# A change to a kernel

A Trainium2 kernel in raw Bass. Each change is traced through the code before it is run; then its result is given, and at the end why.

## The inputs

From the reference program:

~~~python
D_MODEL = 1024
BATCH = 1
SEQ = 512
DEPTH = 1
D_MIX = D_MODEL
GLA_HEADS = 4
GLA_DV = D_MIX // 2 // GLA_HEADS
GLA_DK = GLA_DV // 2
GLA_LOWRANK = 16
GLA_TAU = 16.0
GLA_CHUNK = 64
SWA_HEADS = 8
SWA_KV_HEADS = 2
SWA_HD = (D_MIX - GLA_HEADS * GLA_DV) // SWA_HEADS
SWA_WINDOW = 128
D_FF = 2816
CONV_K = 3
EPS = 1e-6
GLA_Q = GLA_HEADS * GLA_DK
GLA_K = GLA_HEADS * GLA_DK
GLA_V = GLA_HEADS * GLA_DV
GLA_R = GLA_HEADS * GLA_DV
SWA_Q = SWA_HEADS * SWA_HD
SWA_K = SWA_KV_HEADS * SWA_HD
SWA_V = SWA_KV_HEADS * SWA_HD
SPLITS = (GLA_Q, GLA_K, GLA_V, GLA_R, GLA_LOWRANK, SWA_Q, SWA_K, SWA_V)
P_IN = sum(SPLITS)
DEPTH_2 = 2
N_MIXERS = 3
HEAD_DIM = 64
BLOCK = 128
D_FF_2 = 4 * D_MODEL
A_HEADS = D_MODEL // HEAD_DIM
A_GROUPS = ((128, 1, 6), (512, 4, 5), (2048, 16, 5))
B_HEADS = D_MODEL // (2 * HEAD_DIM)
C_HEADS = D_MODEL // HEAD_DIM
C_KV_HEADS = 4
C_GROUP = C_HEADS // C_KV_HEADS
GRID_W = 64
ROPE_THETA = 10000.0
AXIS_ROPE_DIM = HEAD_DIM // 2
def setup_inputs(seed=0):
    out = dict(first_inputs(seed))
    for name, value in second_inputs(seed + 1).items():
        if name != "x":
            out[name + "_2"] = value
    return out
def setup_inputs(seed=0):
    import zlib
    import numpy as np
    out = dict(_drawn_inputs(seed))
    spreads = {}
    factors = {'mix_norm': 3.506,
     'b_alpha': 3.941,
     'gla_norm': 7.061,
     'q_norm': 8.0,
     'k_norm': 8.0,
     'sinks': 17.351,
     'ffn_norm': 4.826,
     'conv_b': 4.433,
     'norm_mix_g_2': 5.208,
     'norm_final_g_2': 8.303,
     'b_lambda_2': 4.96,
     'b_subln_g_2': 64.0,
     'norm_mlp_g_2': 8.0}
    for name, (base, spread) in spreads.items():
        noise = np.random.default_rng([zlib.crc32(name.encode()), seed]).standard_normal(out[name].shape)
        drawn = base * np.exp(spread * noise) if base else spread * noise
        out[name] = __import__('jax').numpy.asarray(drawn.astype(out[name].dtype))
    for name, factor in factors.items():
        out[name] = (out[name] * factor).astype(out[name].dtype)
    return out
~~~

## The kernel

This version passes the check below. Parts that the changes do not touch are left out, as marked.

~~~python
import math
from contextlib import ExitStack
import numpy as np
import concourse.bass as bass
from concourse import mybir
F32 = mybir.dt.float32
F32R = mybir.dt.float32r
ALU = mybir.AluOpType
ACT = mybir.ActivationFunctionType
P = 128
S = 512
D = 1024
KD = D // P
# ... lines 14 to 29 left out
OUT_DVE = 6
# ... lines 31 to 142 left out
def program(nc, x_in, params, consts, buckets, swa_table, weights, pairs, tables, out):
    with ExitStack() as ctx:
        def sb(name, shape, dt=F32):
            return ctx.enter_context(nc.sbuf_tensor(name, shape, dt))
        def sem(name):
            return ctx.enter_context(nc.semaphore(name))
# ... lines 149 to 158 left out
        with nc.sbuf_tensor("y", [P, 2, KD, HS], F32) as y:
            pass
        with nc.sbuf_tensor("xn_raw", [P, 2 * KD, S], F32) as xn_raw:
            pass
        xn_hi = sb("xn_hi", [P, KD, S], F32R)
        xn_lo = sb("xn_lo", [P, KD, S], F32R)
        stage = sb("stage", [P, 2, KD, P])
        w_hi = sb("w_hi", [P, 2, KD, P], F32R)
        w_lo = sb("w_lo", [P, 2, KD, P], F32R)
        with nc.sbuf_tensor("ff_space", [P, 2 * KD, S], F32) as early_space:
            with nc.sbuf_tensor("z", [P, N_IN, S], F32) as z, nc.sbuf_tensor("qkv", [P, 2, 3, S], F32) as qkv, \
                    nc.sbuf_tensor("prob", [P, 2, 2, S], F32) as prob, \
                    nc.sbuf_tensor("v_tok", [P, 2, 2, NQ, P], F32) as v_tok:
                pass
        with nc.sbuf_tensor("arena_raw", [P, 2 * NF1, S], F32) as arena_raw:
            pass
        arena = sb("arena", [P, 2 * NF1, S], F32R)
        v_split = sb("v_split", [P, 2, 2, NQ, P], F32R)
        with nc.sbuf_tensor("bias_slots", [P, 7, S], F32R) as bias_slots:
            pass
        bias = sb("bias", [P, 2, 2, EXT])
        tmp = sb("tmp", [P, 4, S])
        rstd = sb("rstd", [P, S])
        with nc.sbuf_tensor("rstd_slot", [P, S], F32R) as rstd_slot:
            pass
        rstd_h = sb("rstd_h", [P, S])
        con = sb("con", [P, N_CON])
        sm = sb("sm", [P, 2, 8])
        rc = sb("rc", [P, 2, 8])
        es = sb("es", [P, 2, 8])
        lhe = sb("lhe", [P, 2, NQ, 6])
        par = sb("par", [P, N_PAR])
        mean_r = sb("mean_r", [P, P], F32R)
# ... lines 192 to 197 stand in the diff
        up_slots += [v_split[:, a, b].rearrange("p t f -> p (t f)") for a in range(2) for b in range(2)]
        up_slots += [xn_hi[:, 0], xn_hi[:, 1]]
        up_hi = {k: up_slots[2 * i] for i, k in enumerate(SLOT_ORDER)}
        up_lo = {k: up_slots[2 * i + 1] for i, k in enumerate(SLOT_ORDER)}
        def up_raw(q, r):
            if q % 2:
                return stage[:, r].rearrange("p k c -> p (k c)")
            blocks = xn_raw[:, KD + 2 * r:KD + 2 * r + 2] if q else arena_raw[:, 12 + 2 * r:14 + 2 * r]
            return blocks.rearrange("p k s -> p (k s)")
        def up_s3(q):
            return xn_raw[:, 3 - q % 2] if q else arena_raw[:, 10]
        def up_s4(q):
            return xn_raw[:, 4] if q else arena_raw[:, 11]
        p1_copy, u2_copy, u3_copy = rstd[:, 0:HS], rstd[:, HS:S], xn_raw[:, 7, 0:HS]
        f1 = [arena_raw[:, f] for f in range(N_IN_ARENA)] + [xn_raw[:, k] for k in (12, 13, 14, 15, 5, 6)]
        f1_hi = [(w_hi, w_lo)[f // 2 % 2][:, f // 4].rearrange("p (a k) c -> p a (k c)", a=2)[:, f % 2] for f in range(N_EARLY)]
        f1_hi += [bias_slots[:, f - N_EARLY] for f in range(N_EARLY, NF_PLAIN - 1)]
        f1_hi.append(rstd_slot[:])
        f1_lo = [arena[:, f] for f in range(N_EARLY)] + [xn_hi[:, k] for k in (0, 1, 2, 3, 4, 7)] + [xn_lo[:, k] for k in range(2)]
        def down_home(j):
            if j < KD:
                a = N_IN_ARENA + 4 * F_FREE[j % 2]
                return arena[:, a:a + 2], arena[:, a + 2:a + 4]
            if j == KD:
                return arena[:, 20:22], arena[:, 22:24]
            return [v_split[:, a].rearrange("p b t f -> p b (t f)") for a in range(2)]
        def down_hi(t):
            j = t - T_DOWN1
            return w_hi[:, t % 2] if j >= KD + 2 else down_home(j)[0].rearrange("p a (c f) -> p (a c) f", f=P)
        def down_lo(t):
            j = t - T_DOWN1
            return w_lo[:, t % 2] if j >= KD + 2 else down_home(j)[1].rearrange("p a (c f) -> p (a c) f", f=P)
# ... lines 230 to 241 left out
        quad_in = [[prob[:, r].rearrange("p h s -> p (h s)") for r in range(2)],
                   [stage[:, r].rearrange("p k c -> p (k c)") for r in range(2)]]
# ... lines 244 to 247 left out
        FC_LO = 24
        fc_hi = arena[:, 0:14].rearrange("p k s -> p (k s)").rearrange("p (i c s) -> p i c s", i=4, c=7)
        fc_lo = arena[:, FC_LO:FC_LO + 14].rearrange("p k s -> p (k s)").rearrange("p (i c s) -> p i c s", i=4, c=7)
        flat_tmp = tmp[:].rearrange("p a s -> p (a s)")
        outer_sums = flat_tmp[:, 5 * HS:8 * HS].rearrange("p (c s) -> p c s", c=3)[:, 0:3:2]
        oT = z[:, 0:KD, :]
        pT = z[:, KD:2 * KD, :].rearrange("p (h k) s -> p h k s", h=2)
        banks = [ctx.enter_context(nc.psum_tensor(f"bank{i}", [P, S], F32)) for i in range(8)]
        G = banks[0:2]
        SC = banks[2:4]
        TR = banks[4:6]
        OB = banks[6]
        MB = banks[7]
        END_MEAN = (MB, OB)
        R1, R2, R5 = SC, TR[0][:, 0:HS], MB[:, 0:HS]
        SUM_X, SUM_Y = TR[1], OB
        ROOT, T12, B12 = MB, OB, TR[0][:, 0:HS]
        def up_bank(i, p_):
            if i < N_PLAIN:
                return banks[2 * ((N_PLAIN - 1 - i) % 2) + p_]
            return (G, (SUM_X, SUM_Y))[i == NF1 - 1][p_]
        def pcol(name, a=0, b=None):
            s, e = _cols[name]
            return par[:, s + a:(e if b is None else s + b)]
        def ccol(name):
            s, e = _ccols[name]
            return con[:, s:e]
        ident = ccol("ident")
        par_in = sem("par_in")
        con_in, buckets_in = sem("con_in"), sem("buckets_in")
# ... lines 278 to 283 stand in the diff
        tile_done = sem("tile_done")
        evac = [sem(f"evac{i}") for i in range(2)]
        x_in_done = [sem(f"x_in{i}") for i in range(len(X_PARTS))]
        const_ready, acc_zero = sem("const_ready"), sem("acc_zero")
        sq_ready, acc_done, ss_done = sem("sq_ready"), sem("acc_done"), sem("ss_done")
        rstd_ready = sem("rstd_ready")
        glr_made = sem("glr_made")
        glr_done, glr_parts, gate_in = sem("glr_done"), sem("glr_parts"), sem("gate_in")
        gate_abs, gate_log = sem("gate_abs"), sem("gate_log")
        decay_sum, decay_exp, decay_diff, key_exp = sem("decay_sum"), sem("decay_exp"), sem("decay_diff"), sem("key_exp")
        gla_keys = sem("gla_keys")
        turned_in, turned_out = sem("turned_in"), sem("turned_out")
        state_in, state_out = sem("state_in"), sem("state_out")
        gla_a, gla_masked, gla_o, gla_sq, gla_ss = sem("gla_a"), sem("gla_masked"), sem("gla_o"), sem("gla_sq"), sem("gla_ss")
        gla_r, swn_r, post_r = sem("gla_r"), sem("swn_r"), sem("post_r")
        gla_t, gla_hi, gla_lo = sem("gla_t"), sem("gla_hi"), sem("gla_lo")
        gla_last_lo = sem("gla_last_lo")
        gla_queries, gla_x_ready = sem("gla_queries"), sem("gla_x_ready")
        swn_sq, swn_ss, swn_done = sem("swn_sq"), sem("swn_ss"), sem("swn_done")
        swn_hi, swn_lo = sem("swn_hi"), sem("swn_lo")
        gv_sum, gv_steps, gv_ready = sem("gv_sum"), sem("gv_steps"), sem("gv_ready")
        sig_done, gla_ln = sem("sig_done"), sem("gla_ln")
        swa_hi, swa_lo = sem("swa_hi"), sem("swa_lo")
        conv_0, conv_1, conv_2, silu_done, f_made = sem("conv_0"), sem("conv_1"), sem("conv_2"), sem("silu_done"), sem("f_made")
        ffh_ready, ff_ready = sem("ffh_ready"), sem("ff_ready")
        up_moved = sem("up_moved")
        factor_made, factor_low = sem("factor_made"), sem("factor_low")
        out_half = sem("out_half")
        tab_mm, tab_sb, tables_saved = sem("tab_mm"), sem("tab_sb"), sem("tables_saved")
        lam_steps = sem("lam_steps")
# ... lines 314 to 319 left out
        scaled_out, final_ready, final_pool = sem("scaled_out"), sem("final_ready"), sem("final_pool")
# ... lines 321 to 329 left out
        out_sent = sem("out_sent")
# ... lines 331 to 334 left out
        def link(key, eng, ins):
            at[key] += 1
            ins.then_inc(chains[key], 1)
# ... lines 338 to 409 left out
        def _(sp):
            def load(m, p_, first=False):
                if not first:
                    sp.wait_ge(lo_ready, 2 * m + p_ - 1)
                if isinstance(m, int):
                    src = weights[2 * m + p_]
                else:
                    src = weights[bass.ds(2 * m + p_, 1)].rearrange("o p c -> (o p) c")
                sp.dma_start(stage[:, p_].rearrange("p k c -> p (k c)"), src).then_inc(stage_full[p_], 16)
            def loads(t0, t1):
                with sp.Fori(t0 // 2, t1 // 2) as m:
                    for p_ in range(2):
                        load(m, p_)
            def quad_load(q, r):
                if q >= 2:
                    sp.wait_ge(slot_low, UP_LOWS + 5 * (q - 2) + (LO_POOL[HI_S4] if r == 0 else LO_POOL[HI_A22]))
                sp.dma_start(quad_in[q % 2][r], pairs[2 * (Q_UP + q) + r]).then_inc(quad_full[q % 2], 16)
            def mlp2_loads(l):
                for n in range(N_CH):
                    t = T_MLP2[l] + KD * n
                    q = quad_at(l, n)
                    if n:
                        for r in range(2):
                            quad_load(q, r)
                        sp.wait_ge(slot_low, UP_LOWS + 5 * q)
                        loads(t, t + 2)
                    loads(t + 2, t + 4)
                    if n == 0:
                        sp.wait_ge(xn_ready, KD * (4 + 2 * l))
                        for r in range(2):
                            quad_load(q, r)
                    loads(t + 4, t + 8)
                    for r in range(2):
                        sp.wait_ge(lo_ready, t + KD - 1 + r)
                        quad_load(q + 1, r)
                    for j in range(2, QUADS):
                        for r in range(2):
                            quad_load(q + j, r)
                if l == 0:
                    sp.wait_ge(slot_low, UP_LOWS + 5 * quad_at(1, 0))
            def bias_load(core, table, p, q_, used):
                if used is not None:
                    sp.wait_ge(core.maxed, used)
                if core is swa:
                    sp.dma_start(swa_bias[:, q_], table[p]).then_inc(bias_in[q_], 16)
                elif core is dil and not near(p):
                    sp.dma_start(bias[:, q_, :, 3 * P:4 * P], toeplitz(tables[2], p)).then_inc(bias_in[q_], 16)
                else:
                    sp.dma_start(bias[:, q_], toeplitz(table, p)).then_inc(bias_in[q_], 16)
            def x_load(i):
                a, b = X_PARTS[i]
                sp.dma_start(x_space[:, X_AT + a * S:X_AT + b * S], x_in[:, X_AT + a * S:X_AT + b * S]).then_inc(x_in_done[i], 16)
            def first_slab():
                sp.dma_start(stage[:, 0, 0:4].rearrange("p k c -> p (k c)"), weights[0][:, 0:4 * P]).then_inc(first_half, 16)
            first_slab()
            x_load(1)
            x_load(2)
            sp.dma_start(stage[:, 1].rearrange("p k c -> p (k c)"), weights[1]).then_inc(stage_full[1], 16)
            x_load(3)
# ... lines 469 to 476 stand in the diff
            bias_load(swa, swa_table, 2, 0, 8)
            loads(12, 16)
            bias_load(swa, swa_table, 3, 1, 16)
            loads(16, T_MLP1)
            sp.wait_ge(swa.maxed, 8 * 4)
            sp.wait_ge(gla_o, 2)
            sp.dma_start(flat_bias[:, 2 * S:4 * S], buckets).then_inc(buckets_in, 16)
            loads(T_MLP1, T_MLP1 + 4)
            sp.wait_ge(tab_sb, 2)
            for l in range(2):
                for b in range(2):
                    sp.dma_start(tables[l][:, b * S:(b + 1) * S], table_sb[l][32 * b:32 * b + 16]).then_inc(tables_saved, 16)
            sp.dma_start(tables[2], table_sb[0][64:80, 0:256]).then_inc(tables_saved, 16)
            def up_load(q):
                if q == 1:
                    sp.wait_ge(lo_ready, T_DOWN1)
                elif q >= 2:
                    sp.wait_ge(slot_low, UP_LOW_AT[HI_A22, q - 2])
                if q == 2:
                    sp.wait_ge(tile_done, T_DOWN1)
                for r in range(2):
                    sp.dma_start(up_raw(q, r), pairs[2 * q + r]).then_inc(quad_full[q % 2], 16)
            loads(T_MLP1 + 4, T_MLP1 + 8)
            up_load(0)
            loads(T_MLP1 + 8, T_DOWN1)
            for q in range(1, Q_UP):
                up_load(q)
            sp.wait_ge(slot_low, UP_LOW_AT[HI_A22, Q_UP - 1 - (Q_UP % 2)])
            loads(T_DOWN1, T_DOWN1 + KD + 4)
            sp.wait_ge(tile_done, T_DOWN1 + KD)
            for r in range(2):
                quad_load(0, r)
            loads(T_DOWN1 + KD + 4, T_QKV[0])
            for r in range(2):
                sp.wait_ge(lo_ready, T_QKV[0] - 1 + r)
                quad_load(1, r)
            for j in range(2, QUADS):
                for r in range(2):
                    quad_load(j, r)
            sp.wait_ge(tables_saved, 80)
            sp.wait_ge(tile_done, T_QKV[0])
            for p in range(2):
                bias_load(dil, tables[0], p, p, None)
            sp.wait_ge(slot_low, UP_LOWS + 5 * QUADS)
            for l, core in enumerate((dil, dif)):
                T = T_QKV[l]
                loads(T, T + 2)
                if l == 1:
                    sp.wait_ge(dil.maxed, 8 * PAIRS)
                    for p in range(2):
                        bias_load(core, tables[l], p, p, None)
                loads(T + 2, T + 8)
                for p in range(1, PAIRS - 1):
                    bias_load(core, tables[l], p + 1, (p + 1) % 2, 8 * p)
                    a = 3 * p + 5 if l == 1 or p <= NEAR else 2 * p + 8
                    for t in range(T + a, T + a + (3 if l == 1 or p < NEAR else 2)):
                        load(t // 2, t % 2)
                if l == 0:
                    loads(T + 2 * PAIRS + 6, T_MLP2[0] + 2)
# ... lines 536 to 545 stand in the diff
            def split_lo(m, p_):
                pool.wait_ge(hi_ready, 2 * m + p_ + 1)
# ... lines 548 to 554 stand in the diff
                for k in (4 * half, 4 * half + 2):
                    ins = nc.gpsimd.tensor_tensor(w_lo[:, t, k:k + 2], stage[:, t, k:k + 2],
                                                  w_hi[:, t, k:k + 2].bitcast(F32), ALU.subtract)
                if half:
                    ins.then_inc(lo_ready, 1)
            def gla_low(i):
                pool.wait_ge(gla_hi, i + 1)
                nc.gpsimd.tensor_tensor(ff_lo[:, HEAD_AT[i]], gla_x[i], ff_hi[:, HEAD_AT[i]].bitcast(F32),
                                        ALU.subtract).then_inc(gla_lo, 1)
            def swn_low(i):
                pool.wait_ge(swn_hi, i + 1)
                if i:
                    pool.wait_ge(swn_ss, i)
                nc.gpsimd.tensor_tensor(swn_split[:, 1], tmp[:, i % 2], swn_split[:, 0].bitcast(F32),
                                        ALU.subtract).then_inc(swn_lo, 1)
            for t in range(2, T_OUT + 3):
                if t == 7:
                    swn_low(1)
                split_lo(t // 2, t % 2)
                if t - 1 in SUMS_AT and t != 7:
                    swn_low(SUMS_AT.index(t - 1))
            gla_low(0)
            gla_low(1)
            split_lo(T_OUT // 2 + 1, 1)
            split_lo(T_OUT // 2 + 2, 0)
            split_lo(T_OUT // 2 + 2, 1)
            def split_los(t0, t1):
                with pool.Fori(t0 // 2, t1 // 2) as m:
                    for p_ in range(2):
                        split_lo(m, p_)
# ... lines 585 to 640 left out
            def up_low(k, q):
                a1, a2 = up_raw(q, 0), up_raw(q, 1)
                raw = {HI_A11: a1[:, 0:S], HI_A12: a1[:, S:], HI_A22: a2[:, S:], HI_S3: up_s3(q), HI_S4: up_s4(q)}[k]
                pool.wait_ge(slot_high, UP_HIGH_AT[k, q])
                nc.gpsimd.tensor_tensor(up_lo[k], raw, up_hi[k].bitcast(F32), ALU.subtract).then_inc(slot_low, 1)
# ... lines 646 to 649 left out
            def down_low(t):
                for k in range(0, KD if t >= T_DOWN1 + KD else N_EARLY, KD // 4):
                    ks = slice(k, k + KD // 4)
                    ins = nc.gpsimd.tensor_tensor(down_lo(t)[:, ks], stage[:, t % 2, ks], down_hi(t)[:, ks].bitcast(F32), ALU.subtract)
                ins.then_inc(lo_ready, 1)
            def down_split_lo(t):
                pool.wait_ge(hi_ready, t + 1)
# ... lines 657 to 735 left out
            for h in range(2):
# ... lines 737 to 739 left out
                for k in range(OUT_DVE, KD):
                    yk = y[:, 1 - h, k]
                    nc.gpsimd.tensor_tensor(yk, yk, rstd[:, cols], ALU.mult).then_inc(final_pool, 1)
        @block.tensor
        def _(pe):
            skip = [0]
            def tile(m, p_, hi, lo, nk=KD, ready=None, late=None, inside=None, at=3):
                pe.wait_ge(hi_ready, 2 * m + p_ + 1)
                if not (isinstance(m, int) and m == 0):
# ... lines 749 to 752 left out
                def highs(ks, first):
                    for k in ks:
# ... lines 755 to 758 left out
                        pe.matmul(G[p_][:], w_hi[:, p_, k], hi[:, k], start=(first and k == ks[0]), stop=False)
                        mm = pe.matmul(G[p_][:], w_hi[:, p_, k], lo[:, k], start=False, stop=False)
                    return mm
                def lows(ks, last):
                    for k in ks:
                        mm = pe.matmul(G[p_][:], w_lo[:, p_, k], hi[:, k], start=False, stop=(last and k == ks[-1]))
                    return mm
                if inside is not None:
# ... lines 767 to 769 left out
                    pe.wait_ge(lo_ready, 2 * m + p_ + 1)
                    lows(ks, True).then_inc(tile_done, 1)
                elif ready is None and late is None:
                    highs(ks, True).then_inc(hi_free, 1)
                    pe.wait_ge(lo_ready, 2 * m + p_ + 1)
                    lows(ks, True).then_inc(tile_done, 1)
                else:
                    highs(ks[:-1], True)
                    pe.wait_ge(lo_ready, 2 * m + p_ + 1)
# ... lines 779 to 781 left out
            def part(t, hi, lo, ks, first=False, last=False):
                m, p_ = t // 2, t % 2
                if first:
                    pe.wait_ge(hi_ready, t + 1)
                    pe.wait_ge(lo_ready, t + 1)
                    pe.wait_ge(evac[p_], m - skip[0])
                for k in ks:
                    pe.matmul(G[p_][:], w_hi[:, p_, k], hi[:, k], start=(first and k == ks[0]), stop=False)
                    mm = pe.matmul(G[p_][:], w_hi[:, p_, k], lo[:, k], start=False, stop=False)
                if last:
                    mm.then_inc(hi_free, 1)
                for k in ks:
                    mm = pe.matmul(G[p_][:], w_lo[:, p_, k], hi[:, k], start=False, stop=(last and k == ks[-1]))
# ... lines 795 to 818 left out
            def dense(T, t, a, b):
                E, p_ = T // 2 - skip[0], t % 2
                for i in range(a, b):
                    k = i // 2 if i < 2 * KD else i - 2 * KD
                    if i == 0:
                        pe.wait_ge(hi_ready, T + t + 1)
                        pe.wait_ge(evac[p_], E + t // 2)
                    if i == 2 * KD:
                        pe.wait_ge(lo_ready, T + t + 1)
                    mm = pe.matmul(G[p_][:], (w_hi if i < 2 * KD else w_lo)[:, p_, k],
# ... lines 829 to 833 left out
            def out_part(T, E, d, half, ks=None):
# ... lines 835 to 838 left out
                if first:
                    pe.wait_ge(hi_ready, t + 1)
                    pe.wait_ge(evac[dd], E + k0 + d // 2)
                for k in ks:
                    w = w_hi[:, p_, 4 * dd + k - k0]
# ... lines 844 to 847 left out
                pe.wait_ge(lo_ready, t + 1)
                for k in ks:
                    mm = pe.matmul(G[dd][:], w_lo[:, p_, 4 * dd + k - k0], ff_hi[:, k], start=False, stop=(k == k0 + 3))
# ... lines 851 to 965 left out
            def gv_tile(j):
# ... lines 967 to 969 left out
                for kk in range(2):
                    k = 2 * j + kk
                    pe.wait_ge(*((first_hi, 1) if k == 0 else (hi_ready, j + 1)))
                    w = w_hi[:, p_, slabs[kk]].rearrange("p k c -> p (k c)")
# ... lines 974 to 980 left out
                pe.wait_ge(lo_ready, j + 1)
                for kk in range(2):
                    k = 2 * j + kk
                    w = w_lo[:, p_, slabs[kk]].rearrange("p k c -> p (k c)")
# ... lines 985 to 1081 left out
            def up_tile(i, p_):
                m, u = T_MLP1 // 2 + i, up_bank(i, p_)
                pe.wait_ge(hi_ready, 2 * m + p_ + 1)
                if i >= 2:
                    pe.wait_ge(conv_2, 2 * (i - 2) + p_ + 1)
                for k in range(KD):
                    if i == p_ == 0:
                        pe.wait_ge(xn_ready, KD + k + 1)
                    pe.matmul(u[:], w_hi[:, p_, k], xn_hi[:, k], start=(k == 0), stop=False)
                    mm = pe.matmul(u[:], w_hi[:, p_, k], xn_lo[:, k], start=False, stop=False)
                mm.then_inc(hi_free, 1)
                pe.wait_ge(lo_ready, 2 * m + p_ + 1)
                for k in range(KD):
                    mm = pe.matmul(u[:], w_lo[:, p_, k], xn_hi[:, k], start=False, stop=(k == KD - 1))
# ... lines 1096 to 1154 left out
            def down_tile(j):
# ... lines 1156 to 1161 left out
                pe.wait_ge(hi_ready, t + 1)
# ... lines 1163 to 1170 left out
                pe.wait_ge(lo_ready, t + 1)
# ... lines 1172 to 1521 left out
                turn_p(p, 3)
                out_first(4)
                value(p)
                out_first(5)
                out_part(T + 3 * PAIRS, E + 12, 6, 0, [0, 1])
                head_norm(p)
                out_part(T + 3 * PAIRS, E + 12, 6, 0, [2, 3])
                out_first(7)
                pe.wait_ge(post_lo, 2 * PAIRS - 1)
                out_part(T + 3 * PAIRS, E + 12, 0, 1, [4, 5, 6])
                out_part(T + 3 * PAIRS, E + 12, 1, 1, [4, 5])
                pe.wait_ge(post_lo, 2 * PAIRS)
                out_part(T + 3 * PAIRS, E + 12, 0, 1, [7])
                out_part(T + 3 * PAIRS, E + 12, 1, 1, [6, 7])
                for d in range(2, KD):
                    out_part(T + 3 * PAIRS, E + 12, d, 1)
                skip[0] -= WO_HALVES
            def mlp2(l):
                for n in range(N_CH):
                    t = T_MLP2[l] + KD * n
                    if n == 0:
                        tiles(t, t + KD, xn_hi, xn_lo, ready=(xn_ready, KD * (3 + 2 * l), KD), n=3 + 2 * l)
                    else:
                        tiles(t, t + KD, xn_hi, xn_lo)
                    fast_down(l, n)
            layer_a()
            mlp2(0)
            layer_b()
            mlp2(1)
        @block.scalar
# ... lines 1552 to 1561 stand in the diff
            def root(n):
                if n:
                    square_sum_high(n)
                act.wait_ge(ss_done, n + 1)
                link("act", act, act.activation(rstd[:], MB[:], ACT.Ln, bias=eps_col))
                act.activation(rstd[:], rstd[:], ACT.Exp, scale=-0.5).then_inc(rstd_ready, 1)
            def last_square(h, k):
                cols = slice((1 - h) * HS, (2 - h) * HS)
                act.wait_ge(product_added, UP_ADDED + N_PROD * Q_LAST + LAST_ADDS[(("p3", "u3_1"), ("p2", "p4"))[h][k - KD + 2]])
                act.activation(tmp[:, k % 2, cols], x[:, k, cols], ACT.Square).then_inc(sq_ready, 1)
            def last_scaled(h, k):
                cols = slice((1 - h) * HS, (2 - h) * HS)
                act.activation(y[:, 1 - h, k], x[:, k, cols], ACT.Copy, scale=pcol("final", k, k + 1)).then_inc(scaled_out, 1)
            def last_root(h):
                cols = slice((1 - h) * HS, (2 - h) * HS)
                act.wait_ge(ss_done, 6 + h + 1)
                link("act", act, act.activation(rstd_h[:, cols], END_MEAN[h][:, 0:HS], ACT.Ln, bias=eps_col))
                act.activation(END_MEAN[h][:, 0:HS], rstd_h[:, cols], ACT.Exp, scale=-0.5).then_inc(rstd_ready, 1)
            def last_root_copy(h):
                cols = slice((1 - h) * HS, (2 - h) * HS)
                act.activation(rstd[:, cols], rstd_h[:, cols], ACT.Exp, scale=-0.5).then_inc(rstd_ready, 1)
            def load_exp_and_ln():
                act.add_instruction(mybir.InstLoadActFuncSet(name=nc.get_next_instruction_name(), ins=[], outs=[],
                                                             act_func_set_id=6))
            def exps(i):
                p, n = divmod(i, NQ)
                u, c, (a, b) = p % 2, 2 * n, swa.ranges(p, n)
                act.wait_ge(swa.negated, i + 1)
                act.activation(es[:, u, c:c + 2], es[:, u, c:c + 2], ACT.Exp)
                for h in range(2):
# ... lines 1592 to 1632 left out
                act.wait_ge(decay_sum, j + 1)
                last = qkv[:, j, 0].rearrange("p (c t) -> p c t", t=CHUNK)[:, :, CHUNK - 1]
                act.activation(decay[:, j], last, ACT.Exp, scale=1.0 / 16)
                act.activation(qkv[:, j, 1], qkv[:, j, 0], ACT.Exp, scale=-1.0 / 16)
                act.activation(tmp[:, 2 + j], qkv[:, j, 0], ACT.Exp, scale=1.0 / 16).then_inc(decay_exp, 1)
                act.wait_ge(decay_diff, j + 1)
                act.activation(qkv[:, j, 2], qkv[:, j, 2], ACT.Exp, scale=1.0 / 16).then_inc(key_exp, 1)
            def gla_square(i):
                act.wait_ge(gla_o, i // 2 + 1)
                act.activation(gla_rstd[i], gla_bank[i][:], ACT.Square).then_inc(gla_sq, 1)
                act.wait_ge(gla_sq, i + 1)
                act.activation(gla_square_split[i][0], gla_rstd[i], ACT.Copy).then_inc(square_high, 1)
            def gla_root(i):
                act.wait_ge(gla_ss, i + 1)
                act.activation(gla_rstd[i], SC[i % 2][:], ACT.Ln, bias=eps_col, scale=float(D // P)).then_inc(gla_ln, 1)
                act.wait_ge(gla_ln, i + 1)
                act.activation(gla_rstd[i], gla_rstd[i], ACT.Exp, scale=-0.5).then_inc(gla_r, 1)
            def sigmoid(i):
                in_done(Z_GR + i)
                link("act", act, act.activation(gla_sig[i], z[:, Z_GR + i], ACT.Exp, scale=-1.0))
                link("act", act, act.activation(gla_sig[i], gla_sig[i], ACT.Ln, bias=1.0))
                act.activation(gla_sig[i], gla_sig[i], ACT.Exp, scale=-1.0).then_inc(sig_done, 1)
            def gla_high(i):
                act.wait_ge(gla_x_ready, i + 1)
                act.activation(ff_hi[:, HEAD_AT[i]], gla_x[i], ACT.Copy).then_inc(gla_hi, 1)
            def split(t):
                split_hi(t // 2, t % 2)
            def x_high(k):
                for i, (a, b) in enumerate(X_PARTS):
                    if k == a:
# ... lines 1663 to 1676 stand in the diff
            x_high(1)
            x_high(2)
            x_high(3)
            act.wait_ge(stage_full[1], 16)
            act.activation(w_hi[:, 1], stage[:, 1], ACT.Copy).then_inc(hi_ready, 1)
            x_square(0)
            x_square(1)
# ... lines 1684 to 1689 stand in the diff
            x_high(7)
            x_square(4)
            x_square(5)
            split(3)
            x_square(6)
            x_square(7)
            act.wait_ge(par_in, 16)
            act.wait_ge(const_ready, 1)
            square_sum_high(0)
            act.wait_ge(con_in, 16)
            act.activation(mean_r[:], ccol("mean_d"), ACT.Copy).then_inc(mean_ready, 1)
            act.activation(mean_h[:], ccol("mean_64"), ACT.Copy).then_inc(mean_ready, 1)
            split(4)
            act.wait_ge(gv_sum, 1)
            act.activation(gv_rstd, MB[:, 0:8], ACT.Ln, bias=eps_col).then_inc(gv_steps, 1)
            act.wait_ge(gv_steps, 1)
            act.activation(gv_rstd, gv_rstd, ACT.Exp, scale=-0.5).then_inc(gv_steps, 1)
            split(5)
            root(0)
            act.wait_ge(glr_parts, 1)
            act.activation(glr_split[:, 0], qkv[:, 0, 2], ACT.Copy).then_inc(glr_parts, 1)
            for t in range(N_GV, N_IN):
                if t in TURN_AT and t != 9:
                    copy(2 * TURN_AT.index(t))
                if t in SUMS_AT and t not in (6, 9):
                    swn_square(SUMS_AT.index(t))
                if t == 9:
                    copy(1)
                if t - 1 in SCORE_AT:
                    exps(2 * SCORE_AT.index(t - 1) + 1)
# ... lines 1720 to 1804 left out
            def up_high(k, q):
                a1, a2 = up_raw(q, 0), up_raw(q, 1)
                raw = {HI_A11: a1[:, 0:S], HI_A12: a1[:, S:], HI_A22: a2[:, S:], HI_S1: SUM_Y[:], HI_S2: SUM_X[:],
# ... lines 1808 to 1813 left out
                    act.wait_ge(tile_done, T_DOWN1)
                act.activation(up_hi[k], raw, ACT.Copy).then_inc(slot_high, 1)
            def p1_copied(q):
                act.wait_ge(product_done, N_PROD * q + UP_AT[HI_A11])
                act.wait_ge(*((product_added, 4 * (q - 1) + C_00) if q else (up_moved, N_UP1)))
                act.activation(p1_copy, R1[q % 2][:, 0:HS], ACT.Copy).then_inc(up_moved, 1)
            def p5_copied(q):
                act.wait_ge(product_done, N_PROD * q + UP_AT[HI_S1])
                if q >= N_ASIDE:
                    act.wait_ge(conv_2, 2 * (N_PLAIN + q))
                elif q:
                    act.wait_ge(product_added, 4 * (q - 1) + C_11)
                if q == Q_UP - 1 and q >= N_ASIDE:
                    act.wait_ge(sum_made, N_SUM * q + UP_SUM_LOW[HI_S1])
                act.activation(p5_home(q), R5, ACT.Copy).then_inc(up_moved, 1)
            def u2_copied(q):
                act.wait_ge(product_done, N_PROD * q + UP_AT[HI_S2])
                if q:
                    act.wait_ge(product_added, 4 * (q - 1) + C_01)
                act.activation(u2_copy, R1[q % 2][:, 0:HS], ACT.Copy).then_inc(up_moved, 1)
            def u3_copied(q):
                act.wait_ge(product_done, N_PROD * q + UP_AT[HI_S3])
                if q:
                    act.wait_ge(product_added, 4 * (q - 1) + C_11)
                act.activation(u3_copy, R1[q % 2][:, 0:HS], ACT.Copy).then_inc(up_moved, 1)
            def f_high(f):
                act.wait_ge(f_made, f + 1)
                if f < N_EARLY:
                    act.wait_ge(tile_done, T_DOWN1)
                else:
# ... lines 1844 to 1850 stand in the diff
                    act.wait_ge(hi_free, t - 1)
                act.activation(down_hi(t), stage[:, t % 2], ACT.Copy).then_inc(hi_ready, 1)
            split_hi(T_MLP1 // 2 + 1, 0)
            for i in range(N_PLAIN - 1):
                conv_0_of(i, 0)
                split_hi(T_MLP1 // 2 + i + 1, 1)
                if i == N_PLAIN - 2:
                    act.wait_ge(tables_saved, 80)
                    up_copy(0)
                silu(i)
                conv_0_of(i, 1)
                if i == N_PLAIN - 3:
                    split_hi(T_MLP1 // 2 + i + 2, 0)
                if i in FACTORS_AT:
                    factor_highs(FACTORS_AT.index(i))
                if i < N_PLAIN - 3:
                    split_hi(T_MLP1 // 2 + i + 2, 0)
            up_high(HI_A11, 0)
            up_high(HI_S1, 0)
            up_high(HI_A12, 0)
            conv_0_of(N_PLAIN - 1, 0)
            up_high(HI_S2, 0)
            act.wait_ge(ff_ready, FF_PREP)
            act.wait_ge(factor_low, X_LOWS)
            up_high(HI_S4, 0)
            for q in range(Q_UP):
                i, more = N_PLAIN + q, q + 1 < Q_UP
                if q == 0:
                    p1_copied(0)
                    conv_0_of(i - 1, 1)
# ... lines 1881 to 2265 left out
        def _(dve):
            def low_x(i, k, n, g0):
# ... lines 2268 to 2276 left out
                if not (isinstance(i, int) and n == 0 and i == 0 and k == 0):
# ... lines 2278 to 2315 left out
            def dlink(ins):
                link("dve", dve, ins)
# ... lines 2318 to 2322 left out
            dve.tensor_copy(w_hi[:, 0, 0:4], stage[:, 0, 0:4]).then_inc(first_hi, 1)
# ... lines 2324 to 2599 left out
            def up_sum(q, k):
                a1, a2 = up_raw(q, 0), up_raw(q, 1)
                if k == HI_S1:
# ... lines 2603 to 2605 left out
                    ins = dve.tensor_tensor(SUM_Y[:], SUM_X[:], a2[:, S:], ALU.add)
                elif k == HI_S3:
                    if q >= 2:
                        dve.wait_ge(slot_low, UP_LOW_AT[HI_S3, q - 2])
                    ins = dve.tensor_tensor(up_s3(q), a1[:, 0:S], SUM_X[:], ALU.subtract)
                elif k == HI_S2:
                    dve.wait_ge(sum_made, N_SUM * q + UP_SUM[HI_S3])
                    ins = dve.tensor_tensor(SUM_X[:], SUM_Y[:], a1[:, 0:S], ALU.subtract)
                else:
# ... lines 2615 to 2617 left out
                    ins = dve.tensor_tensor(up_s4(q), a1[:, S:], SUM_X[:], ALU.subtract)
                ins.then_inc(sum_made, 1)
# ... lines 2620 to 2623 left out
            def c_00(q):
                dve.wait_ge(up_moved, moved_at(q, P1_COPY))
                dve.wait_ge(product_done, N_PROD * q + UP_AT[HI_A12])
                dve.wait_ge(conv_2, 2 * (N_PLAIN + q) - 1)
                if q == Q_UP - 1:
                    dve.wait_ge(sum_made, N_SUM * Q_UP)
                dve.tensor_tensor(up_bank(N_PLAIN + q, 0)[:, 0:HS], p1_copy, R2, ALU.add).then_inc(product_added, 1)
# ... lines 2631 to 2645 left out
            for i in range(N_PLAIN - 1):
                scaled(i, 0)
                if i - 1 in FACTORS_AT:
                    factor_lows(FACTORS_AT.index(i - 1))
                conv(i, 0)
                if i in FACTORS_AT:
                    factors_first(FACTORS_AT.index(i))
                scaled(i, 1)
                if i in FACTORS_AT:
                    factors_second(FACTORS_AT.index(i))
                if i < N_PLAIN - 2:
                    conv(i, 1)
            if N_PLAIN - 2 in FACTORS_AT:
                factor_lows(FACTORS_AT.index(N_PLAIN - 2))
            for k in (HI_S1, HI_S3, HI_S2, HI_S4):
                up_sum(0, k)
            scaled(N_PLAIN - 1, 0)
            up_sum_low(0, HI_S1)
            conv(N_PLAIN - 2, 1)
            conv(N_PLAIN - 1, 0)
            scaled(N_PLAIN - 1, 1)
            up_sum_low(0, HI_S2)
            for q in range(Q_UP):
                i, more = N_PLAIN + q, q + 1 < Q_UP
                if q:
                    c_1(q - 1)
                else:
                    conv(i - 1, 1)
                    c_00(0)
                if more:
# ... lines 2676 to 2686 stand in the diff
                    up_sum_low(q + 1, HI_S1)
                    up_sum_low(q + 1, HI_S2)
                c_01(q)
                if EARLY_AT <= q < EARLY_AT + N_EARLY:
                    f_low(q - EARLY_AT)
                conv(i, 0)
            c_1(Q_UP - 1)
            conv(NF1 - 1, 1)
            def quad_sum(q, i):
                a1, a2 = quad_in[q % 2]
                a11, a12, a22 = a1[:, 0:S], a1[:, S:2 * S], a2[:, S:2 * S]
                if i == 0:
                    dve.wait_ge(slot_high, UP_HIGHS + N_HIGH * q + 1)
                    dve.wait_ge(quad_full[q % 2], UP_FULL[q % 2] + 32 * (q // 2 + 1))
                    if q:
                        dve.wait_ge(sum_made, UP_SUMS + N_SUM * q)
                    else:
                        dve.wait_ge(tile_done, T_DOWN1 + KD + 2)
                    ins = dve.tensor_tensor(SUM_Y[:], SUM_X[:], a22, ALU.add)
                elif i == 1:
                    if q:
                        dve.wait_ge(slot_low, UP_LOWS + 5 * (q - 1) + LO_POOL[HI_S3])
                    ins = dve.tensor_tensor(s3_sum, a11, SUM_X[:], ALU.subtract)
                elif i == 2:
                    dve.wait_ge(sum_made, UP_SUMS + N_SUM * q + SUM_AT[HI_S3])
                    ins = dve.tensor_tensor(SUM_X[:], SUM_Y[:], a11, ALU.subtract)
                else:
                    dve.wait_ge(sum_made, UP_SUMS + N_SUM * q + SUM_AT[HI_S2])
                    if q:
                        dve.wait_ge(slot_low, UP_LOWS + 5 * (q - 1) + LO_POOL[HI_S4])
                    ins = dve.tensor_tensor(s4_sum, a12, SUM_X[:], ALU.subtract)
                ins.then_inc(sum_made, 1)
# ... lines 2719 to 3184 left out
            def finish(h, k):
                yk = y[:, 1 - h, k]
                dve.tensor_tensor(yk, yk, END_MEAN[h][:, 0:HS], ALU.mult).then_inc(final_ready, 1)
# ... lines 3188 to 3219 left out
            for k in range(1, OUT_DVE):
                finish(0, k)
            dve.wait_ge(rstd_ready, 9)
            for k in range(OUT_DVE):
# ... lines 3224 to 3332 left out
def kernel(**inputs):
# ... lines 3334 to 3336 left out
    arrays = {
# ... lines 3338 to 3343 left out
        "weights": _weights(i),
# ... lines 3345 to 3353 left out
~~~

## The check

Each version is built for the chip and then run in the instruction-level simulator with its race detector on. The run must end, and the outputs must be finite and agree with the reference within bounds. A version can fail by a data race, a semaphore race, a deadlock, NaN or inf, wrong values, a read of memory that it has not written, or a refusal by the build. The simulator fills memory that was never written with NaN and refuses most reads of bytes that still belong to an earlier tile. The race detector takes semaphore waits and drains, with what follows from them, as order. Queue order serves between TensorE's matmuls and transposes, except in the row-tile case below; on another engine it does not order a compute instruction's write after an earlier compute instruction's read, whatever the distance. It also counts as data races, when nothing orders them, two engines on one PSUM bank and 32-partition quadrant, reads included; two matmuls from different row tiles of one tiling mode into one bank and quadrant; and two Pool instructions in which different Q7 cores both read or both write the same 16 partitions, the cores being counted from each operand's start partition. A wait on an engine's compute instruction covers its earlier compute instructions. Most reads of SBUF or PSUM bytes last written under another tensor's name are refused, padding included.

## Change 1, to the kernel above

~~~diff
--- before.py
+++ after.py
@@ -192,6 +192,7 @@
         mean_h = sb("mean_h", [P, P], F32R)
         ff_hi, ff_lo, zr = arena[:, 0:KD], arena[:, KD:2 * KD], arena[:, 2 * KD:2 * KD + N_IN]
         flat_bias = bias[:].rearrange("p a b c -> p (a b c)")
+        third_raw = arena_raw[:, 16:18].rearrange("p a (k c) -> p (a k) c", c=P)
         factor = arena[:, N_IN_ARENA:2 * NF1].rearrange("p (c a r) s -> p c a (r s)", c=7, a=2)
         factor_parts = [arena_raw[:, 6:10].rearrange("p k s -> p (k s)"), v_tok[:].rearrange("p a b t f -> p (a b t f)")]
         up_slots = [bias_slots[:, k] for k in range(7)] + [rstd_slot[:]]
@@ -278,6 +279,7 @@
         first_half = sem("first_half")
         first_hi = sem("first_hi")
         stage_full = [sem(f"stage_full{i}") for i in range(2)]
+        second_half = sem("second_half")
         hi_ready = sem("hi_ready")
         lo_ready = sem("lo_ready")
         hi_free = sem("hi_free")
@@ -469,8 +471,8 @@
             sp.dma_start(par[:], params).then_inc(par_in, 16)
             x_load(4)
             sp.dma_start(con[:], consts).then_inc(con_in, 16)
-            for p_ in range(2):
-                load(1, p_)
+            sp.dma_start(third_raw.rearrange("p k c -> p (k c)"), weights[2]).then_inc(stage_full[0], 16)
+            load(1, 1)
             for p in range(2):
                 bias_load(swa, swa_table, p, p, None)
             loads(4, 12)
@@ -536,10 +538,9 @@
                 else:
                     loads(T + 3 * PAIRS + 2, T_MLP2[1] + 2)
                 mlp2_loads(l)
-            for h in range(2):
-                for k in (0, 2, 6, 4):
-                    sp.wait_ge(*((final_ready, OUT_DVE * h + k + 2) if k < OUT_DVE else (final_pool, (KD - OUT_DVE) * (h + 1))))
-                    sp.dma_start(out[:, 1 - h, k:k + 2], y[:, 1 - h, k:k + 2]).then_inc(out_sent, 16)
+            for h, a, b in [(0, 0, 1), (0, 1, 3), (0, 6, 8), (0, 3, 6), (1, 0, 2), (1, 2, 4), (1, 6, 8), (1, 4, 6)]:
+                sp.wait_ge(*((final_ready, OUT_DVE * h + b) if b <= OUT_DVE else (final_pool, (KD - OUT_DVE) * (h + 1))))
+                sp.dma_start(out[:, 1 - h, a:b], y[:, 1 - h, a:b]).then_inc(out_sent, 16)
             sp.wait_ge(out_sent, 16 * KD)
         @block.gpsimd
         def _(pool):
@@ -548,7 +549,8 @@
                 pool.wait_ge(tile_done, 2 * m + p_ - 1)
                 for k in range(0, KD, KD // 4):
                     ks = slice(k, k + KD // 4)
-                    ins = nc.gpsimd.tensor_tensor(w_lo[:, p_, ks], stage[:, p_, ks], w_hi[:, p_, ks].bitcast(F32), ALU.subtract)
+                    raw = third_raw if isinstance(m, int) and (m, p_) == (1, 0) else stage[:, p_]
+                    ins = nc.gpsimd.tensor_tensor(w_lo[:, p_, ks], raw[:, ks], w_hi[:, p_, ks].bitcast(F32), ALU.subtract)
                 ins.then_inc(lo_ready, 1)
             for t, half in ((0, 0), (0, 1), (1, 0), (1, 1)):
                 pool.wait_ge(*((first_hi, 1) if t == half == 0 else (hi_ready, t + 1)))
@@ -1552,10 +1554,11 @@
         def _(act):
             skip = [0]
             def split_hi(m, p_, first=False):
-                act.wait_ge(stage_full[p_], 16 * (m + 1))
+                act.wait_ge(stage_full[p_], 16 * (m + p_))
                 if not first:
                     act.wait_ge(hi_free, 2 * m + p_ - 1)
-                act.activation(w_hi[:, p_], stage[:, p_], ACT.Copy).then_inc(hi_ready, 1)
+                raw = third_raw if isinstance(m, int) and (m, p_) == (1, 0) else stage[:, p_]
+                act.activation(w_hi[:, p_], raw, ACT.Copy).then_inc(hi_ready, 1)
             def square_sum_high(n):
                 act.wait_ge(acc_done, KD * (n + 1))
                 act.activation(square_split[:, 0], acc, ACT.Copy).then_inc(norm_high, 1)
@@ -1663,14 +1666,14 @@
                         act.wait_ge(x_in_done[i], 16)
                 act.activation(xn_hi[:, k], x[:, k], ACT.Copy, scale=mix_norm[:, k:k + 1]).then_inc(xh_ready, 1)
             def second_slab():
-                act.wait_ge(stage_full[0], 16)
+                act.wait_ge(second_half, 16)
                 act.activation(w_hi[:, 0, 4:8], stage[:, 0, 4:8], ACT.Copy).then_inc(hi_ready, 1)
             def x_square(k):
                 if k >= 2:
                     act.wait_ge(acc_done, k - 1)
                 act.activation(tmp[:, k % 2], x[:, k], ACT.Square).then_inc(sq_ready, 1)
             act.dma_start(x_space[:, 0:X_AT + S], x_in[:, 0:X_AT + S]).then_inc(x_in_done[0], 16)
-            act.dma_start(stage[:, 0, 4:8].rearrange("p k c -> p (k c)"), weights[0][:, 4 * P:8 * P]).then_inc(stage_full[0], 16)
+            act.dma_start(stage[:, 0, 4:8].rearrange("p k c -> p (k c)"), weights[0][:, 4 * P:8 * P]).then_inc(second_half, 16)
             load_exp_and_ln()
             x_high(0)
             second_slab()
@@ -1684,6 +1687,7 @@
             x_high(4)
             x_high(5)
             x_square(2)
+            act.wait_ge(lo_ready, 1)
             split(2)
             x_square(3)
             x_high(6)
@@ -1844,7 +1848,7 @@
                     act.wait_ge(product_done, N_PROD * Q_UP)
                 act.activation(f1_hi[f], f1[f], ACT.Copy).then_inc(ffh_ready, 1)
             def down_split_hi(t):
-                act.wait_ge(stage_full[t % 2], 16 * (t // 2 + 1))
+                act.wait_ge(stage_full[t % 2], 16 * (t // 2 + t % 2))
                 if t < T_DOWN1 + 2:
                     act.wait_ge(product_done, N_PROD * (Q_UP - 1) + t - T_DOWN1 + 1)
                 else:
@@ -2676,11 +2680,11 @@
                     up_sum(q + 1, HI_S1)
                     up_sum(q + 1, HI_S3)
                     up_sum(q + 1, HI_S2)
-                if q == 1:
-                    c_00(1)
+                if q in (1, 2):
+                    c_00(q)
                 if q:
                     conv(i - 1, 1)
-                if q > 1:
+                if q > 2:
                     c_00(q)
                 if more:
                     up_sum(q + 1, HI_S4)
~~~

### Trace

1. The hunks in order:
 - `third_raw`, a view of `arena_raw[:, 16:18]` as [P, 8, 128].
 - new semaphore `second_half`.
 - SP: slab 2 goes to `third_raw` without the `lo_ready` wait; `load(1, 1)` stays.
 - SP tail: eight output DMAs with new ranges of k and new waits on `final_ready`/`final_pool`.
 - Pool `split_lo`: raw source for (1, 0).
 - ACT `split_hi`: threshold `16 * (m + p_)`, raw source for (1, 0).
 - ACT `second_slab` and its DMA: `second_half` in place of `stage_full[0]`.
 - ACT: `wait_ge(lo_ready, 1)` before `split(2)`.
 - `down_split_hi`: threshold.
 - DVE: `c_00(2)` moves in front of `conv(i - 1, 1)`.

2. Shape of `third_raw`. `arena_raw[:, 16:18]` is [P, 2, 512] fp32; (k c) splits 512 into 4 × 128, and (a k) merges with strides 512 and 128, so the view is contiguous, [P, 8, 128]. Flattened it is 1024 columns, as `weights[2]` must be for the old `load`. No memory is added. The operands are fp32 SBUF on ACT and Pool, which both may read SBUF. Legal.

3. Whose bytes are these? `early_space` takes 16 blocks and is released before `arena_raw` takes the same start, so `z` begins at block 16. `third_raw` lies on `z[:, 0:2]`, and also on `zr`'s first two. Question: is it read under the name that wrote it? The DMA writes under `arena_raw`; ACT and Pool read that same view. That holds unless something writes z blocks 0 and 1 earlier.

4. Who writes `z[:, 0:2]` first? The gv tiles take k = 2j and 2j+1 with 512 weight columns each, so tiles 0 to 3 (k = 0..7) make one sum that ends with tile 3. Such a result, or that of any later tile, follows PE's `wait_ge(lo_ready, j + 1)` at j = 3, so lo_ready ≥ 4. Pool raises lo_ready to 3 when it has read `third_raw`, and it got there after `hi_ready` ≥ 3, ACT's read. A writer of z that waits for the tile is therefore behind both reads. The writers' lines are left out, as are any earlier scratch uses of these two blocks; nothing printed puts one there.

5. Counts on `stage_full[0]`. Before: tile 0's half gave 16, tile 2 gave 32. Now tile 2 gives 16 and tile 4 gives 32. `16 * (m + p_)`: (1, 0) is 16, (2, 0) is 32, a middle one such as (6, 0) is 96, the sixth load on that slot. For p_ = 1: (0, 1) is the explicit 16, (1, 1) is 32, (2, 1) is 48, unchanged. `down_split_hi` with t even gives 16 * t/2, with t odd 16 * (t//2 + 1). The same shift. No other wait on `stage_full` is printed except tile 1's literal 16.

6. Could two DMAs on `stage_full[0]` be in flight together? `load(2, 0)` waits lo_ready ≥ 3. That needs hi_ready ≥ 3, which needs `stage_full[0]` ≥ 16. The first DMA has posted all of its 16. The Trainium skill's DMA page warns of exactly this mixing of partial counts; the chain excludes it. `second_half` has one DMA and one wait.

7. The removed wait. `load(1, 0)` waited for lo_ready ≥ 1, and ACT's split of tile 2 inherited from it that Pool had finished reading `w_hi[:, 0]` for tile 0. Is the overwrite of `w_hi[:, 0]` now unordered? `act.wait_ge(lo_ready, 1)` stands directly before `split(2)`; Pool attaches that increment to tile 0's last subtraction. `hi_free` ≥ 1 covers PE's reads. Closed. Can that wait hang? Pool's tile 0 needs `first_hi` (DVE) and hi_ready ≥ 1, given by `second_slab`, which is earlier on ACT. It does not hang.

8. `stage[:, 0]` reuse: `load(2, 0)` at lo_ready ≥ 3 follows tile 0's Pool reads, and hi_ready ≥ 3 covers ACT's earlier read. DVE's read of `stage[:, 0, 0:4]` precedes `first_hi`, which Pool waited for. `load(1, 1)` still waits lo_ready ≥ 2. `isinstance(m, int)` keeps loop registers on `stage`; only t = 2 gives the int pair (1, 0). ACT and Pool thus pick the same source.

9. Output tail. h = 0 ranges 0:1, 1:3, 6:8, 3:6 cover 0..7 once; h = 1 has 0:2, 2:4, 6:8, 4:6. Waits for h = 0: final_ready 1, 3, then final_pool 2, then final_ready 6. For h = 1: 8, 10, final_pool 4, final_ready 12. DVE increments once per k, six per half. Is k = 0 the first finish? The printed loop starts at 1, and the old wait of 2 guarded k = 0 and 1, so finish(0, 0) came before it. Eight DMAs give 128 = 16 * KD.

10. `c_00(2)`, i = N_PLAIN + 2. It waits `conv_2` ≥ 2(N_PLAIN + 2) − 1 = 2(i − 1) + 1, which is conv(i − 1, 0), done at the end of trip 1. It needs no count from conv(i − 1, 1). Its target is `G[0]` (or SUM_X if i is last, with the `sum_made` wait for that case); conv(i − 1, 1) belongs to the other bank of the pair. The G[0] readers are ordered by the same `conv_2` wait as at q = 1.

11. Can moving it close a cycle? `c_00(2)` needs p1's copy and product A12. `p1_copied(2)` waits for product A11 and `product_added` of trip 1's c_00, both earlier. `p5_copied(q)` for q ≥ N_ASIDE waits `conv_2` ≥ 2(N_PLAIN + q), which is conv(i − 1, 1), now behind `c_00(2)`. If ACT ran p5's copy before p1's there, DVE and ACT would wait on each other. At q = 0 the printed code calls `p1_copied` first; the order at q = 2, and N_ASIDE, are left out. With p1 first, such a wait for q ≥ N_ASIDE would be met by conv(i − 1, 1), behind `c_00(2)`. PE's next product into R5 is the only thing p5's copy visibly holds. No cycle follows from the printed lines.

12. Weighing. The riskiest new access is ACT's overwrite of `w_hi[:, 0]` without the old load's wait; `act.wait_ge(lo_ready, 1)` closes it. The `stage_full` thresholds agree at each trip tried, and the output ranges are complete. What remains open is unseen: an early user of z blocks 0 and 1, and ACT's order around p5 in trip 2, a deadlock if adverse. The forecast is that the version passes.

Verdict before the run: it passes the check (chance of passing: 77 in 100).

### Result

The version passed the check. It also gave the right result on a Trainium2 chip.

## Why change 1 passed

A near version failed with a data race:

~~~text
RaceCondition: Single-core race (core 0)
WRITE(w_hi) without proper synchronization with prior op READ(w_hi) which is Pool instruction #6, but this WRITE is only synchronized with Pool instructions through #4.
Prior Instruction I-1076 :  PL TensorTensor wait:S[first_hi]>=1 out=[dt.float32r@w_lo_set:[[2048, 128], [1, 256]]] in=[dt.float32@stage_set:[[2048, 128], [1, 256]], dt.float32@w_hi_set:[[2048, 128], [1, 256]]] op=AluOpType.subtract 
Current Instruction I-14281 : ACT Activation wait:S[hi_free]>=1 out=[dt.float32r@w_hi_set:[[2048, 128], [1, 1024]]] in=[dt.float32@arena_raw_set+8192:[[22528, 128], [1, 1024]], 0, 1, 0] func=ActivationFunctionType.Copy  update:S[hi_ready]++1
~~~

From that version to this one:

~~~diff
--- before.py
+++ after.py
@@ -1688,4 +1688,5 @@
             x_high(5)
             x_square(2)
+            act.wait_ge(lo_ready, 1)
             split(2)
             x_square(3)
~~~

The easiest place to break was the overwrite of `w_hi[:, 0]` by `split(2)`. In the old kernel ACT waited for `stage_full[0]`, filled by `load(1, 0)`, and that load had waited for `lo_ready` ≥ 2·1 + 0 − 1 = 1. Pool's reads of `w_hi[:, 0]` for tile 0 were ordered through the DMA. The change sends slab 2 to `third_raw` with no such wait, so the chain is gone.

The near version lacks only `act.wait_ge(lo_ready, 1)`. Its message names the pair: ACT's activation reads `arena_raw_set+8192`, which is block 16 (16 · 512), hence `third_raw`, and waits `hi_free` ≥ 1; Pool's subtraction waiting `first_hi` ≥ 1 reads `w_hi`. `hi_free` covers only PE's reads.

The added wait meets the increment on tile 0's last Pool subtraction. The rule comes from the stated check and the message: a compute write needs a semaphore path from another engine's earlier read of the same bytes, and a wait on a compute instruction of an engine covers its earlier compute instructions. The wait cannot hang on the printed lines, since `first_hi` comes from DVE and `hi_ready` ≥ 1 from `second_slab`, earlier on ACT.

The thresholds `16 * (m + p_)` match the load moved off slot 0's count, and the eight output DMAs still total 16 · 8 = 128. The chip run also gave the right result.

The trace in hindsight. Step 7 decided it, naming both the lost chain and the line that replaces it. Step 11 has a false phrase: "the only thing p5's copy visibly holds". That copy also carries `.then_inc(up_moved, 1)`, and `c_00` waits on `up_moved`. The other counts recompute: 16, 32 and 96 in step 5, 1, 3, 6, 8, 10, 12 in step 9, and 2·N_PLAIN + 3 in step 10. Step 4 on early users of `z[:, 0:2]` and step 11 on ACT's order in trip 2 rested on left-out lines; the pass settles both doubts for this version in the simulator.

To carry over. When a load is moved to a fresh buffer and drops its wait, check which other buffer's reuse, here `w_hi`, was ordered through that load, and find the wait that now orders it.
